# A change to a kernel

A Trainium2 kernel in raw Bass. Each change is traced through the code before it is run; then its result is given, and at the end why.

## The inputs

From the reference program:

~~~python
D_MODEL = 1024
BATCH = 1
SEQ = 256
DEPTH = 2
GRID_W = 64
CTX_LEN = 256
N_EVEN = (DEPTH + 1) // 2
N_ODD = DEPTH // 2
EPS = 1e-6
A_CH = D_MODEL // 2
CONV_K = 31
B_CH = D_MODEL // 2
B_HEADS = 8
B_HD = B_CH // B_HEADS
CHUNK = 128
IN_E = 2 * A_CH + 2 * B_CH
QK_NOPE = 128
QK_ROPE = 64
V_HD = 128
MLA_HEADS = D_MODEL // V_HD
Q_RANK = 384
KV_RANK = 256
IN_O = Q_RANK + KV_RANK + QK_ROPE
ROPE_AXIS = QK_ROPE // 2
ROPE_FREQS = ROPE_AXIS // 2
ROPE_BASE = 10000.0
Q_BLOCK = 128
ATTN_SCALE = (QK_NOPE + QK_ROPE) ** -0.5
D_FF = 2816
N_EXPERTS = 8
TOP_K = 2
D_EXPERT = 3584
DEPTH_2 = 1
HEAD_DIM = 64
ATTN_SCALE_2 = HEAD_DIM ** -0.5
SWA_HEADS = 8
SWA_KV_HEADS = 2
SWA_WINDOW = 128
SWA_Q = SWA_HEADS * HEAD_DIM
SWA_KV = SWA_KV_HEADS * HEAD_DIM
SSM_WIDTH = 512
SSM_GROUP = 16
SSM_GROUPS = SSM_WIDTH // SSM_GROUP
SSM_STATE = 64
DT_MIN = 0.001
DT_MAX = 0.1
MOBA_HEADS = 8
MOBA_KV_HEADS = 2
MOBA_BLOCK = 256
MOBA_TOPK = 3
MOBA_Q_CHUNK = 64
MOBA_Q = MOBA_HEADS * HEAD_DIM
def setup_inputs(seed=0):
    out = dict(first_inputs(seed))
    for name, value in second_inputs(seed + 1).items():
        if name != "x":
            out[name + "_2"] = value
    return out
def setup_inputs(seed=0):
    import zlib
    import numpy as np
    out = dict(_drawn_inputs(seed))
    spreads = {}
    factors = {'e_conv_b': 8.0,
     'e_ln_a_g': 7.093,
     'e_ln_a_b': 7.167,
     'e_ln_v_g': 8.0,
     'e_ln_v_b': 8.0,
     'e_b_s': 8.0,
     'o_g_q': 8.0,
     'o_g_kv': 8.0,
     'norm_mix_2': 5.911,
     'sinks_2': 77.425,
     'lam_re_2': 64.0,
     'lam_im_2': 37.52,
     'log_step_2': 39.384,
     'b_re_2': 52.28,
     'b_im_2': 53.024,
     'c_re_2': 52.872,
     'c_im_2': 51.68,
     'norm_ffn_2': 8.721,
     'norm_final_2': 22.541}
    for name, (base, spread) in spreads.items():
        noise = np.random.default_rng([zlib.crc32(name.encode()), seed]).standard_normal(out[name].shape)
        drawn = base * np.exp(spread * noise) if base else spread * noise
        out[name] = __import__('jax').numpy.asarray(drawn.astype(out[name].dtype))
    for name, factor in factors.items():
        out[name] = (out[name] * factor).astype(out[name].dtype)
    return out
~~~

## The kernel

This version passes the check below. Parts that the changes do not touch are left out, as marked.

~~~python
from contextlib import ExitStack
from dataclasses import dataclass
import numpy as np
import concourse.bass as bass
from concourse import mybir
F32 = mybir.dt.float32
F32R = mybir.dt.float32r
I32 = mybir.dt.int32
ALU = mybir.AluOpType
ACT = mybir.ActivationFunctionType
AX = mybir.AxisListType.X
P = 128
D = 1024
T = 256
KT = D // P
DEPTH = 2
EPS = 1e-6
CONV_K = 31
PAD = CONV_K // 2
B_HEADS = 8
MLA_HEADS = 8
NOPE, ROPE, V_HD = 128, 64, 128
Q_RANK, KV_RANK = 384, 256
MLA_SCALE = (NOPE + ROPE) ** -0.5
D_FF = 2816
FT = D_FF // P
N_EXPERTS = 8
D_EXPERT = 3584
ET = D_EXPERT // P
SPARE = 5
N_ITEMS = N_EXPERTS + SPARE
# ... lines 32 to 38 stand in the diff
SWA_WINDOW = 128
SSM_TILES = 16
UNITS = 2 * MLA_HEADS
S_BANKS = (0, 1, 2, 7)
def mla_unit(u):
    return 2 * (u // 4) + u % 2, P * (u // 2 % 2)
SSM_L = 128
FF2 = 4096
SLOPES = 2.0 ** (-8.0 * np.arange(1, N_HEADS2 + 1) / N_HEADS2)
RING = 3
SLOT = 4096
N_ADA = 24
CH_OUT0 = N_ADA
CH_UP, CH_DOWN, CH_KV, CH_Q, CH_UKV, CH_UQ, CH_WO = 26, 37, 43, 44, 45, 46, 48
N_FIRST = 50
TWO_PARTS = range(CH_UP, CH_DOWN)
UP_WIDE = 1024
UP_BLOCKS = -(-D_EXPERT // UP_WIDE)
HALVES, UP_HALVES = 42, 28
PLACES = 12
def up_half(m):
    block, r = divmod(m, 8)
    if block < UP_BLOCKS - 1:
        return block, r // 4, [2 * (r % 4), 2 * (r % 4) + 1]
    return block, r // 2, [4 * (r % 2) + k for k in range(4)]
def block_halves(block):
    return 8 if block < UP_BLOCKS - 1 else 4
def sub_block(block):
    return 512 if block < UP_BLOCKS - 1 else 256
def block_of_tile(i):
    return min(i // 8, UP_BLOCKS - 1)
LARGE, MIDDLE, LOW, SMALL = (64, 64, 32), (64, 32), (64,), (32,)
@dataclass(frozen=True)
class Group:
    first: int
    members: tuple
    up1: tuple
    up3: tuple
    turn: tuple
    down: tuple
    scatter: tuple
    gathered: tuple
    turn_after: tuple
    put_parts: int
    def parts(self):
        out, at = [], 0
        for j, widths in enumerate(self.members):
            for i, w in enumerate(widths):
                out.append((j, w, 64 * i, at))
                at += w
        return out
    def of_member(self, j):
        return [p for p, part in enumerate(self.parts()) if part[0] == j]
    def cap(self):
        return sum(sum(m) for m in self.members)
    def per_bank(self):
        fit = 512 // self.cap()
        return next(n for n in (8, 4, 3, 2) if n <= fit)
    def order(self):
        out = []
        for block in range(UP_BLOCKS):
            for j in range(len(self.members)):
                out += [(j, 8 * block + m) for m in range(block_halves(block))]
        return out + [(j, m) for j in range(len(self.members)) for m in range(UP_HALVES, HALVES)]
    def at(self, j, m):
        return self.order().index((j, m))
    def small_parts(self):
        return [p for p, part in enumerate(self.parts()) if part[1] == 32]
    def up_done(self, j, block, mat):
        return self.at(j, 8 * block + block_halves(block) // 2 * (mat + 1) - 1)
    def event(self, block, p):
        return block * len(self.parts()) + p
    def cross(self, block, p):
        small = self.small_parts()
        return block * len(small) + small.index(p)
    def turn_at(self, block, p):
        return self.up_done(self.parts()[p][0], block, 1) + self.turn_after[p]
    def turn_before(self, block, p):
        own = self.event(block, p)
        users = [self.event(b, q) for b in range(block + 1) for q in range(len(self.parts())) if self.turn[q] == self.turn[p]]
        return max((u for u in users if u < own), default=None)
    def downs(self):
        return self.at(0, UP_HALVES)
def one(first, widths, up1, up3, turn, down, gathered=(0, 1), put_parts=None):
# ... lines 123 to 132 stand in the diff
FLUSH_AT, ADD_AT, PUT_AT, PUT_SB_AT, SELECT_AT, GATHER_AFTER = 1, 3, 4, 5, 12, 5
def before(count, n=len(GROUPS)):
    return sum(count(g) for g in GROUPS[:n])
def events_of(g):
    return UP_BLOCKS * len(g.parts())
def crosses_of(g):
    return UP_BLOCKS * len(g.small_parts())
def halves_of(g):
    return HALVES * len(g.members)
STATIC_HALVES = before(halves_of)
LOOP_PLACES = [(STATIC_HALVES + j) % PLACES for j in range(7)]
STATIC_USES = [len(range(p, STATIC_HALVES, PLACES)) for p in range(PLACES)]
ADA_BANKS = (4, 5)
LNA_BANK = 6
ADA_FIRST = 4
ADA_PART = 4
COL_GROUPS = 4
Z_GROUPS = 16
def taps_after(m):
    first, last = (max(0, 2 * CONV_K * (n - 3) // (Z_GROUPS - 5)) for n in (m, m + 1))
    return range(first, last)
def ada_after(m):
    first, last = (ADA_FIRST + max(0, (N_ADA - ADA_FIRST) * (n - 2) // (Z_GROUPS - 2)) for n in (m, m + 1))
    return range(first, last)
def z_group(m):
    return (m // 2, m % 2) if m < 8 else (m % 4, m // 4)
C2_A, C2_B, C2_QA, C2_QM, C2_GATE, C2_SWA, C2_MOBA, C2_GLU, C2_SSM, C2_OUT, C2_FF1, C2_FF2 = (
    0, 1, 2, 3, 4, 10, 11, 12, 13, 14, 16, 24)
N_SECOND = 32
def parts(n):
    return 2 if n in TWO_PARTS else 1
def landed(n):
    return 16 * sum(parts(m) for m in range(n % RING, n + 1, RING))
def landed2(n):
    return 16 * sum(parts(m) for m in range(n % RING, N_FIRST, RING)) + 16 * (n // RING + 1)
QUARTER, SPLIT = SLOT // 4, 4
HALF = SLOT // 2
FU_PAIR = 4
FU_UP = FU_PAIR * FT
FU_DOWN = FT
FFN_FIRST = 2
def pair_used(p):
    return FU_PAIR * (p + 1) + SPLIT
def half_used(half):
    return FU_UP + FU_DOWN * (half + 1) + SPLIT
F2_CHUNKS = FF2 // 512
F2_UP = 4 * F2_CHUNKS
F2_PAIRS = FF2 // 256
F2_FIRST = 2
REGION = 28288
def columns(sizes):
    at, out = 0, {}
    for name, n in sizes:
        out[name] = (at, at + n)
        at += n
    return out, at
CONST_COLS, N_CONST = columns([("ident", P), ("tri", P), ("iota", P), ("iota8", 8), ("swa_dist", 384),
                               ("moba_dist", 384), ("rot", ROPE), ("cos", T), ("sin", T)])
PARAM_COLS, N_PARAM = columns([("c", 16), ("norm_g", 32), ("b_ada", 96), ("final_g", 8), ("norm_mix", 8),
                               ("norm_ffn", 8), ("norm_final", 8), ("conv_b", 4), ("ln_a_g", 4),
                               ("ln_a_b", 4), ("d_skip", 4), ("g_q", 3), ("g_kv", 2), ("conv_w", 4 * CONV_K),
                               ("lam_re", 16), ("lam_im", 16), ("log_step", 16), ("sinks", 8),
                               ("router", KT * N_EXPERTS)])
FAR = 1e33
NORMS = [(KT, 2, True), (KT, 2, True), (KT, 2, True), (2, 2, False), (3, 1, False), (KT, 1, True),
         (KT, 2, False), (KT, 1, False), (KT, 1, False)]
(N_MIX0, N_FFN0, N_MIX1, N_KV, N_Q, N_MOE, N_MIX2, N_FFN2, N_END2) = range(9)
NORM_BANK = {N_FFN0: 0}
FOLDED = {N_FFN0: (4, 1), N_MIX1: (4, 2), N_MOE: (KT - 1, 3), N_FFN2: (KT - 1, 4)}
def tiles_before(n):
    return sum(kt for kt, _, _ in NORMS[:n])
def modulated_before(n):
    return sum(kt for kt, _, mod in NORMS[:n] if mod)
X_MIX0, X_FFN0, X_MIX1, X_MOE, X_MIX2, X_FFN2 = (KT * i for i in range(1, 7))
PROJ = ([(C2_A, "dup", 0, ("ka", 0)), (C2_A, "dup", 64, ("ka", 1)), (C2_A, "tok", 128, ("va", 0)),
         (C2_A, "feat", 256, ("u", 0)), (C2_A, "feat", 384, ("u", 1)),
         (C2_B, "feat", 0, ("u", 2)), (C2_B, "feat", 128, ("u", 3)),
         (C2_B, "feat", 256, ("qm", 0)), (C2_B, "feat", 384, ("qm", 1))]
        + [(C2_QA, "feat", 128 * i, ("qa", i)) for i in range(4)]
        + [(C2_QM, "feat", 128 * i, ("qm", 2 + i)) for i in range(2)]
# ... lines 213 to 219 left out
def build(nc, A, out):
    with ExitStack() as ctx:
# ... lines 222 to 339 left out
        s_ht_ready = sem("ht_ready")
        s_he_ready = sem("he_ready")
# ... lines 342 to 384 left out
        psum = ctx.enter_context(nc.psum_tensor("psum", [P, 8, 512], F32))
# ... lines 386 to 705 left out
        def _(pe):
# ... lines 707 to 981 left out
            def gather(g, grp):
# ... lines 983 to 985 left out
                for k in range(KT):
                    b, at = grp.gathered[k // per], cap * (k % per)
# ... lines 988 to 1006 left out
            def turn(grp, block, p, ev):
                j, w, _, _ = grp.parts()[p]
                own, previous = grp.event(block, p), grp.turn_before(block, p)
                pe.wait_ge(s_eh_ready, ev + own + 1)
                if previous is not None:
                    pe.wait_ge(s_he_ready, ev + previous + 1)
                width = sub_block(block)
                inner = e_h[:, p, 0:width].rearrange("p (k s two) -> p k two s", s=P, two=2)
                for c in range(width // P):
                    eh = inner[:, c // 2, c % 2, :]
                    if w == 64:
                        mm = pe.transpose(psum[:, grp.turn[p], P * c:P * c + P], eh, ident)
                    elif c == 0:
                        mm = pe.matmul(psum[:, grp.turn[p], 0:64], eh[0:64, :], ident[0:64, 0:64], start=True, stop=True)
                    else:
                        mm = pe.transpose(psum[:, grp.turn[p], 64 * c:64 * c + 64], eh[0:64, :], ident[0:64, 0:64])
                mm.then_inc(s_ht_ready, 1)
            def experts(g, grp, ev, cr, hv, arrived, previous, following):
                parts = grp.parts()
                n = len(parts)
                pe.wait_ge(s_xg_ready, g + 1)
                for at, (j, m) in enumerate(grp.order()):
                    own = grp.of_member(j)
                    p, count = arrived(at)
                    pe.wait_ge(place_in[p], count)
                    place = half_place(p)
                    if m < UP_HALVES:
                        block, mat, ks = up_half(m)
                        width = sub_block(block)
                        w = place.rearrange("p (k n) -> p k n", k=len(ks))
                        if ks[0] == 0:
                            larges = [q for q in own if parts[q][1] == 64]
                            smalls = [q for q in own if parts[q][1] == 32]
                            if mat == 0:
                                if block and larges:
                                    pe.wait_ge(s_up_silu, ev + grp.event(block - 1, larges[-1]) + 1)
                                if smalls and grp.cross(block, smalls[0]):
                                    pe.wait_ge(s_up_cross, cr + grp.cross(block, smalls[0]))
                            else:
                                if grp.event(block, own[0]):
                                    pe.wait_ge(s_eh_ready, ev + grp.event(block, own[0]))
                                if block == 0 and j == 0 and previous:
                                    pe.wait_ge(s_y_added, 4 * g)
                        for q in own:
                            _, pw, _, slot0 = parts[q]
                            to = (grp.up3 if mat else grp.up1)[q]
                            for i, k in enumerate(ks):
                                for b in range(2):
                                    moving = w[:, i, width * b:width * b + width]
                                    if pw == 64:
                                        for tg in range(2):
                                            r = 64 * b + 32 * tg
                                            mm = pe.matmul(psum[r:r + 32, to, 0:width], x_full[:, k, slot0 + 32 * tg:slot0 + 32 * tg + 32],
                                                           moving, start=(k == 0), stop=(k == KT - 1))
                                    else:
                                        r = 32 * b + 64 * (k % 2)
                                        mm = pe.matmul(psum[r:r + 32, to, 0:width], x_full[:, k, slot0:slot0 + 32],
                                                       moving, start=(k < 2), stop=(k >= KT - 2))
                    else:
                        i0 = 2 * (m - UP_HALVES)
                        if i0 == 0:
                            banks = {grp.down[q] for q in own}
                            if banks & set(grp.up1):
                                pe.wait_ge(s_up_silu, ev + grp.event(UP_BLOCKS - 1, n - 1) + 1)
                            if banks & set(grp.up3):
                                pe.wait_ge(s_eh_ready, ev + grp.event(UP_BLOCKS - 1, n - 1) + 1)
                        if i0 % 8 == 0:
                            pe.wait_ge(s_he_ready, ev + grp.event(block_of_tile(i0), own[-1]) + 1)
                        for q in own:
                            _, pw, _, slot0 = parts[q]
                            for two in range(2):
                                i = i0 + two
                                for half in range(2):
                                    moving = place[:, D * two + 512 * half:D * two + 512 * half + 512]
                                    if pw == 64:
                                        for tg in range(2):
                                            r = 64 * half + 32 * tg
                                            mm = pe.matmul(psum[r:r + 32, grp.down[q], :], he[:, i, slot0 + 32 * tg:slot0 + 32 * tg + 32],
                                                           moving, start=(i == 0), stop=(i == ET - 1))
                                    else:
                                        r = 64 * half + 32 * two
                                        mm = pe.matmul(psum[r:r + 32, grp.down[q], :], he[:, i, slot0:slot0 + 32],
                                                       moving, start=(i < 2), stop=(i >= ET - 2))
                    mm.then_inc(s_half_used, 1)
                    if at == FLUSH_AT and previous:
                        scatter(g, previous, grp.scatter)
                    if at == PUT_AT:
                        if not previous:
                            pe.wait_ge(s_put_first, 1)
                        turn_put(grp.put_parts)
                    for block in range(UP_BLOCKS):
                        for q in range(n):
                            if at == grp.turn_at(block, q):
                                if block == 0 and q == 0:
                                    pe.wait_ge(s_put_sb, g + 1)
                                turn(grp, block, q, ev)
                    if at == grp.downs() + GATHER_AFTER:
                        pe.wait_ge(s_eh_ready, ev + events_of(grp))
                        gather(g + 1, following)
            pe.wait_ge(s_items_ready, 1)
            pe.wait_ge(s_htok_sb, 4)
            gather(0, GROUPS[0])
            for g, grp in enumerate(GROUPS):
                n0 = before(halves_of, g)
                experts(g, grp, before(events_of, g), before(crosses_of, g), n0,
                        lambda at: ((n0 + at) % PLACES, 16 * ((n0 + at) // PLACES + 1)),
                        GROUPS[g - 1].put_parts if g else 0, (GROUPS + (LAST,))[g + 1])
            pe.wait_ge(s_items_ready, 2)
            n_loop = pe.value_load(item_list[0:1, N_ITEMS:N_ITEMS + 1], min_val=1, max_val=1 + SPARE)
            with pe.Fori(0, n_loop) as i:
                experts(i + len(GROUPS), LAST, i * events_of(LAST) + before(events_of), i * crosses_of(LAST) + before(crosses_of),
                        i * HALVES + STATIC_HALVES,
                        lambda m: (LOOP_PLACES[m % 7], i * (16 * HALVES // 7) + 16 * (STATIC_USES[LOOP_PLACES[m % 7]] + m // 7 + 1)),
                        LAST.put_parts, LAST)
            scatter(n_loop + len(GROUPS), LAST.put_parts, LAST.scatter)
            norm(N_MIX2, sq_both, TAIL)
            def project(t):
                n, kind, c, _ = PROJ[t]
                if t in (ci[0] for ci in CHUNK_ITEMS):
                    pe.wait_ge(w_in[n % RING], landed2(n))
                if t == 1:
                    pe.wait_ge(s_norm_std, N_MIX2 + 1)
                if t >= 2:
                    pe.wait_ge(s_proj_sb, t - 1)
                w, b = slot(n), bank(6 + t % 2)
                if kind == "feat":
                    mm = group(b[:, 0:T], [(w[:, k, c:c + P], H[:, 0, k, :]) for k in range(KT)])
                elif kind == "dup":
                    for k in range(KT):
                        if t == 0:
                            pe.wait_ge(s_h_ready, tiles_before(N_MIX2) + k + 1)
                        for half in range(2):
                            mm = pe.matmul(b[64 * half:64 * half + 64, 0:T], w[:, k, c:c + HEAD], H[:, 0, k, :],
                                           start=(k == 0), stop=(k == KT - 1))
                else:
                    for i in range(2):
                        mm = group(b[:, i * P:(i + 1) * P], [(H[:, 0, k, i * P:(i + 1) * P], w[:, k, c:c + P]) for k in range(KT)])
                mm.then_inc(s_proj_ready, 1)
            def state_input(r):
                j = r // 2
                pe.wait_ge(s_proj_sb, U_ITEM[j] + 1)
                if r:
                    pe.wait_ge(s_xs_used, r)
                for v in range(2):
                    for i in range(2):
                        mm = pe.matmul(psum[:, 4 + v, i * T:(i + 1) * T], bb_T[:, v, 2 * r + i, :], u_T[:, j, :],
                                       start=True, stop=True)
                mm.then_inc(s_xs_ready, 1)
            def state_output(j):
                pe.wait_ge(s_hs_ready, 4 * (j + 1))
                pe.wait_ge(s_diag_ready, 1)
                if j:
                    pe.wait_ge(s_y_sb, j)
                pe.wait_ge(s_ao_sb, 2 * j + 1)
                pairs = [(c_wide[:, v, 4 * j + i, :], ssm_h[:, v, i, :]) for i in range(4) for v in range(2)]
                group(bank(3)[:, T:2 * T], pairs + [(diag_d[:, j, :], u_T[:, j, :])]).then_inc(s_y_psum, 1)
            def head_parts(a):
                q, k, v = (qa, ka, va) if a < 8 else (qm, km, vm)
                lo = 64 * (a % 2)
                return q[:, (a % 8) // 2, :], k, v, slice(lo, lo + 64), (a % 8) // 4
            def scores(a):
                q, k, _, rows, g = head_parts(a)
                if a >= 2:
                    pe.wait_ge(s_am_ready, a - 1)
                pe.matmul(bank(a % 2)[:, 0:P], q[rows, 0:P], k[rows, g, 0:P], start=True, stop=True)
                pe.matmul(bank(a % 2)[:, P:P + T], q[rows, P:T], k[rows, g, :], start=True, stop=True).then_inc(s_as_ready, 1)
            def turn2(a):
                pe.wait_ge(s_ap_ready, a + 1)
                if a:
                    pe.wait_ge(s_apt_sb, a)
                for i in range(3):
                    mm = pe.transpose(psum[:, 2, i * P:(i + 1) * P], p2[:, a % 2, i * P:(i + 1) * P], ident)
                mm.then_inc(s_apt_ready, 1)
            def values(a):
                _, _, v, rows, g = head_parts(a)
                pe.wait_ge(s_apt_sb, a + 1)
                if a >= 2 and a % 2 == 0:
                    pe.wait_ge(s_ao_sb, a // 2)
                    pe.wait_ge(s_y_sb, (a // 2 + 1) // 2)
                w = [v[:, i, g * HEAD:(g + 1) * HEAD] for i in range(2)]
                pt = [pT2[:, a % 2, i * P:(i + 1) * P] for i in range(3)]
# ... lines 1188 to 1300 left out
        def _(act):
# ... lines 1302 to 1501 left out
            def tokens(g, grp):
                act.wait_ge(s_gather_ready, g + 1)
                cap, per = grp.cap(), grp.per_bank()
                for b in range(-(-KT // per)):
                    k0, k1 = per * b, min(per * b + per, KT)
                    a = act.activation(x_full[:, k0:k1, 0:cap], bank(grp.gathered[b])[:, 0:cap * (k1 - k0)].rearrange("p (k s) -> p k s", s=cap),
                                       ACT.Copy)
                a.then_inc(s_xg_ready, 1)
            def inner_turned(grp, block, p, ev):
                _, w, _, slot0 = grp.parts()[p]
                c, b = sub_block(block) // P, 2
                act.wait_ge(s_ht_ready, ev + grp.event(block, p) + 1)
                tiles = slice(8 * block, 8 * block + b * c)
                act.activation(he[:, tiles, slot0:slot0 + w].rearrange("p (b c) w -> p c b w", b=b),
                               bank(grp.turn[p])[:, 0:b * c * w].rearrange("p (c b w) -> p c b w", c=c, b=b),
                               ACT.Copy).then_inc(s_he_ready, 1)
# ... lines 1518 to 1523 left out
            def experts(g, grp, ev, cr, hv, previous, following):
                parts = grp.parts()
                for at, (j, m) in enumerate(grp.order()):
                    if at == FLUSH_AT and previous:
                        flush_even(previous, hv)
                    for block in range(UP_BLOCKS):
                        for q in range(len(parts)):
# ... lines 1531 to 1534 left out
                            if block:
                                act.wait_ge(s_ht_ready, ev + grp.event(block - 1, q) + 1)
# ... lines 1537 to 1548 left out
                    for block in range(UP_BLOCKS):
                        for q in range(len(parts)):
                            if at == grp.turn_at(block, q):
                                inner_turned(grp, block, q, ev)
                    if at == grp.downs() + GATHER_AFTER:
                        tokens(g + 1, following)
            act.wait_ge(s_items_ready, 1)
            tokens(0, GROUPS[0])
            for g, grp in enumerate(GROUPS):
                experts(g, grp, before(events_of, g), before(crosses_of, g), before(halves_of, g),
# ... lines 1559 to 1561 left out
            with act.Fori(0, n_loop) as i:
                experts(i + len(GROUPS), LAST, i * events_of(LAST) + before(events_of), i * crosses_of(LAST) + before(crosses_of),
# ... lines 1564 to 1675 left out
        def _(dve):
# ... lines 1677 to 1728 left out
            for t, place in enumerate(SLOT_PLACE):
# ... lines 1730 to 2007 left out
            for t in range(2):
                for part, width in enumerate(MIDDLE):
# ... lines 2010 to 2104 left out
            def experts(g, grp, ev, cr, hv, previous, following, following_first):
                parts = grp.parts()
                for at, (j, m) in enumerate(grp.order()):
# ... lines 2108 to 2111 left out
                    for block in range(UP_BLOCKS):
                        width = sub_block(block)
                        for q in range(len(parts)):
                            done = grp.up_done(parts[q][0], block, 0)
                            if at == done + 1 and parts[q][1] == 32:
                                dve.wait_ge(s_half_used, hv + done + 1)
                                s = grp.cross(block, q)
                                if s:
                                    last = (block, grp.small_parts()[-2]) if q == grp.small_parts()[-1] and len(grp.small_parts()) > 1 else (
                                        block - 1, grp.small_parts()[-1])
                                    dve.wait_ge(s_up_silu, ev + grp.event(*last) + 1)
                                both_rows(0, grp.up1[q], width).then_inc(s_up_cross, 1)
                    for block in range(UP_BLOCKS):
                        width = sub_block(block)
                        for q in range(len(parts)):
                            done = grp.up_done(parts[q][0], block, 1)
                            if at == done + 1:
# ... lines 2129 to 2135 left out
                                dve.wait_ge(s_up_silu, ev + grp.event(block, q) + 1)
                                dve.tensor_tensor(e_h[rows, q, 0:width], e_h[rows, q, 0:width], other, ALU.mult).then_inc(s_eh_ready, 1)
                    if at == SELECT_AT:
                        dve.wait_ge(s_put_turned, g + 1)
                        select(following, following_first)
            dve.wait_ge(s_y_zero, 1)
            for g, grp in enumerate(GROUPS):
                following = (GROUPS + (LAST,))[g + 1]
                experts(g, grp, before(events_of, g), before(crosses_of, g), before(halves_of, g),
                        GROUPS[g - 1] if g else None, following, following.first)
            dve.wait_ge(s_items_ready, 2)
            n_loop = dve.value_load(item_list[0:1, N_ITEMS:N_ITEMS + 1], min_val=1, max_val=1 + SPARE)
            with dve.Fori(0, n_loop) as i:
                experts(i + len(GROUPS), LAST, i * events_of(LAST) + before(events_of), i * crosses_of(LAST) + before(crosses_of),
# ... lines 2150 to 2460 left out
~~~

## The check

Each version is built for the chip and then run in the instruction-level simulator with its race detector on. The run must end, and the outputs must be finite and agree with the reference within bounds. A version can fail by a data race, a semaphore race, a deadlock, NaN or inf, wrong values, a read of memory that it has not written, or a refusal by the build. The simulator fills memory that was never written with NaN and refuses most reads of bytes that still belong to an earlier tile.

## Change 1, to the kernel above

~~~diff
--- before.py
+++ after.py
@@ -32,7 +32,7 @@
 PLACE_CAPS = (96, 160, 96, 96, 96, 64, 32, 32)
 SPARE_CAP = 96
 LEVELS = 2
-SLOT_PLACE = (0, 6, 1, 7, 2, 3, 5, 4)
+SLOT_PLACE = (0, 2, 6, 1, 7, 3, 5, 4)
 HEAD = 64
 SCALE2 = HEAD ** -0.5
 N_HEADS2 = 16
@@ -123,10 +123,9 @@
     return Group(first, (widths,), up1, up3, turn, down, (2, 3, 4, 5), gathered, (2, 2, 3)[:len(widths)],
                  put_parts or len(widths))
 GROUPS = (one(0, MIDDLE, (0, 1), (2, 3), (4, 5), (6, 7)),
-          one(1, SMALL, (0,), (2,), (4,), (7,)),
-          Group(2, (LARGE, SMALL), (0, 1, 6, 6), (2, 3, 7, 7), (4, 5, 4, 5), (0, 1, 6, 7), (2, 3, 4, 5), (0, 1, 2, 3), (3, 3, 6, 2), 4),
-          Group(4, (MIDDLE,), (2, 3), (0, 1), (4, 5), (6, 7), (0, 1, 4, 5), (2, 3), (2, 2), 2),
-          one(5, MIDDLE, (0, 1), (2, 3), (4, 5), (6, 7)),
+          Group(1, (MIDDLE, SMALL), (0, 1, 1), (2, 3, 3), (4, 5, 4), (7, 2, 3), (2, 3, 4, 5), (0, 1), (2, 3, 2), 3),
+          Group(3, (LARGE, SMALL), (0, 1, 6, 6), (2, 3, 7, 7), (4, 5, 4, 5), (0, 1, 6, 7), (2, 3, 4, 5), (0, 1, 6, 5), (3, 3, 6, 2), 4),
+          Group(5, (MIDDLE,), (2, 3), (0, 1), (4, 5), (6, 7), (0, 1, 4, 5), (2, 3), (2, 2), 2),
           one(6, LOW, (0,), (2,), (4,), (6,), put_parts=2))
 LAST = one(7, MIDDLE, (0, 1), (2, 3), (4, 5), (6, 7))
 TAIL = (0, 1, 4, 5, 2, 3, 6, 7)
~~~

### Trace

1. Hunk 1 alters `SLOT_PLACE` only: slots 0..7 now have caps 96, 96, 32, 160, 32, 96, 64, 96. Hunk 2 removes the lone SMALL group and one lone MIDDLE group. It adds group 1, (MIDDLE, SMALL), first 1: up1 (0,1,1), up3 (2,3,3), turn (4,5,4), down (7,2,3), turn_after (2,3,2), put_parts 3. LARGE+SMALL moves to first 3, with `gathered` (0,1,6,5) for (0,1,2,3). The next MIDDLE group moves to first 5.

2. Do slots match groups? Group 0 takes 96; group 1 takes 96 and 32; group 2 takes 160 and 32; group 3 takes 96; group 4 takes 64; LAST takes 96. All equal the place caps. Members total 1+2+2+1+1 = 7, as before, so `STATIC_HALVES` stays 294 and the loop places hold.

3. Group 1 shapes: parts are (0,64,0,0), (0,32,64,64), (1,32,0,96); the cap is 128. `per_bank` gives 4, so 8 k-tiles need two banks, (0,1). Group 2's cap is 192, two per bank, four banks, and four are listed.

4. Shared bank 1 (parts 1 and 2, up1). Member 1, block b waits for `cross(b,2)` = 2b+1 crosses, so part 1 has been crossed. Member 0, block b+1 waits for 2b+2. For large part 0, `s_up_silu` of the previous block guards bank 0. Shared bank 3 (up3): member 1 waits for `s_eh_ready` ev+3b+2, which covers part 1. Both reuses are ordered. The smalls are [1, 2], so `last` names (b,1) for part 2 and (b-1,2) for part 1, both earlier events.

5. Turns. Block 0: `up_done` is 7 for member 0 and 15 for member 1; turns stand at 9, 10, 17. Block 1: 25, 26, 33. Block 3: `up_done` is 51 and 55; turns stand at 53, 54, 57. Bank 4 alternates between parts 0 and 2 with `turn_before` naming the other one. Bank 5 has part 1 only. Does anything wait in a circle? The multiply of part 1, block 3 stands at DVE position 52 and its turn at 54; the silu of block 3, member 0 is needed by 52, while the block 2 turns end at 49. No cycle shows.

6. Down banks. At 56, {7,2} meets up3, so PE waits for `s_eh_ready` ev+12. At 70, {3} does the same. Closed by `if banks & set(grp.up3)`.

7. Gather for group 2 runs at `downs() + GATHER_AFTER` = 56+5 = 61, into banks 0,1,6,5. Banks 0 and 1 are up1 banks, and the wait on `s_eh_ready` ev+12 implies their silus are finished. Bank 6 is not used by group 1's expert matmuls. Bank 5 last held turn (3,1), written by PE at 54 and read by ACT in `inner_turned`, which increments `s_he_ready` as event 10. Safety needs `s_he_ready` >= ev+11.

8. Which he waits precede 61? The turn at 57 has previous event (3,0) = 9, so it waits for ev+10. Down tile i0=0 waits for ev+2 and i0=8 (position 60) waits for event (1,1), ev+5. The wait for (3,1) comes at i0=24, position 68, after the gather. None reaches ev+11.

9. Could `s_eh_ready` ev+12 cover it transitively? It needs DVE's multiply (3,2), hence ACT's silu (3,2). Member 1's mat-0 halves end at 53, so the matching place is position 54, as DVE's cross at `done + 1`. ACT's silu loop precedes its `inner_turned` loop at that position, so silu (3,2) would come before the read of bank 5. ACT's exact silu condition is left out. `s_eh_ready` itself is incremented by DVE, not by that read.

10. Could `gather` hold the wait? Lines 983 to 985 are left out, but it gets only the next g and grp, no ev of the outgoing group, and no printed `gathered` choice before this one met a turn bank. The Trainium skill's PSUM page says two engines on one bank and quadrant at once collide without arbitration, so PE's write needs a semaphore.

11. Remaining: group 2's scatter into bank 5 follows `s_xg_ready`, after `tokens` has read it. Bank 4's last read is covered by the member 1 wait at i0=24. Flush and scatter bodies for three parts are left out.

12. The one open access is PE's gather write to bank 5 against ACT's copy of turn (3,1). The printed waits stop one event short, so a race report is forecast; a hidden wait or a later silu position is what would save it.

Verdict before the run: it fails with a data race (chance of passing: 36 in 100).

### Result

The version failed with a data race.

~~~text
PsumBankConflict: PSUM bank conflict (core 0): PE WRITE(psum) and the earlier Activation READ(psum) both use PSUM bank 5, partitions 0-31, and nothing orders them: the earlier instruction is Activation instruction #484 and engine PE is only synchronized with Activation instructions through #483.
Prior Instruction I-13327 : ACT Activation wait:S[ht_ready]>=19 out=[dt.float32@region_set+16960:[[28288, 128], [192, 2], [384, 2], [1, 32]]] in=[dt.float32@psum_set+2560:[[4096, 128], [1, 128]], 0, 1, 0] func=ActivationFunctionType.Copy  update:S[he_ready]++1
Current Instruction I-6878 :  PE Matmult out=[dt.float32@psum_set+2560:[[4096, 128], [1, 192]]] in=[dt.float32@region_set+5632:[[28288, 128], [1, 192]], dt.float32@region_set+768:[[28288, 128], [1, 128]]] start_tensor_calc=True stop_tensor_calc=False tile_size=(128, 128) tile_position=(0, 0) 
~~~

## Trying a fix

Steps 7, 8 and 12 found it: PE's bank 5 write is group 1's early `gather`, and ACT's read, waiting on `ht_ready` 19 = 8+10+1, is the copy of turn (3,1). Down and turn banks leave only 0, 1 and 6, so the fourth bank needs a `s_he_ready` wait.

~~~diff
--- before.py
+++ after.py
@@ -1102,4 +1102,5 @@
                     if at == grp.downs() + GATHER_AFTER:
                         pe.wait_ge(s_eh_ready, ev + events_of(grp))
+                        pe.wait_ge(s_he_ready, ev + events_of(grp))
                         gather(g + 1, following)
             pe.wait_ge(s_items_ready, 1)
~~~

In group 1 the wait is for 8+12 = 20, past the 19 that the bank 5 copy supplies. Its last turn is issued at 57, and ACT copies it before its own `tokens` at 61, so no circle forms. In the other groups the last turns also precede the gather: 29 before 33, and 57 before 61. The remaining risk is a second fault in the left-out scatter, flush or selection code. Chance of passing: 77 in 100.

The patched version passed the check.

The run confirms that the wait on `s_he_ready` orders the pair and opens no circle; the patched version was not run on a chip. It cures the fault but orders more than needed: the wait stands in every group, though only group 1's turn banks meet the next `gathered`, and there 20 also covers event 11 on bank 4. It gives up overlap between the gather and those copies, and no part of the change.

## Why change 1 failed

A wait proves only what its semaphore's increments follow: the multiplies behind `s_eh_ready` order up-bank readers before the gather, but not a later copy out of a turn bank. Before the change no printed `gathered` met the outgoing group's turn banks, so that wait was enough.

By the PSUM page of the Trainium skill, the hardware neither arbitrates nor stalls such a collision. A chip could let the copy collide with the write, or read gathered values in place of inner values; the failing version was not run on one.

The trace in hindsight. Steps 7 and 8 decided it, and they hold: bank 5 at position 61, with `s_he_ready` proven only to ev+10 where ev+11 was needed.

Step 9 rested on the left-out silu condition. The result shows that the order reaches one ACT instruction short, through #483; that #483 is silu (3,2) is likely, but the message does not name it. Step 10 left open a wait hidden in `gather`; the result settles that none orders this pair. Step 11 left the flush and scatter bodies open; the patched version passed the check with them.

To carry over. When regrouping changes a gather's PSUM banks or the group before it, intersect the gather's banks with every bank the outgoing group still uses, turn banks included. For each shared bank, find a wait whose counted increments come after the last read. On `s_he_ready`, which the reader of a turn bank itself increments, the value must be at least `ev` plus the reader's event number plus one; on another, such as `s_eh_ready` for the up1 banks, trace the order from the read to the increment.
